# A change to a kernel

A Trainium2 kernel in Tile. Each change is traced through the code before it is run; then its result is given, and at the end why.

## The inputs

From the reference program:

~~~python
D_MODEL = 2048
BATCH = 1
SEQ = 256
DEPTH = 2
D_MIX = D_MODEL
A_HEADS = 4
A_HEAD_DIM = 128
A_QK_HALF = A_HEAD_DIM // 2
D_A = A_HEADS * A_HEAD_DIM
B_HEADS = 8
B_HEAD_DIM = 128
D_B = B_HEADS * B_HEAD_DIM
DILATED_PATTERNS = ((128, 1), (512, 4), (2048, 16))
D_C = D_MIX - D_A - D_B
CONV_WIDTH = 31
BLOCK = 128
N_BUCKETS = 32
MAX_DISTANCE = 2048
N_ATTN_HEADS = A_HEADS + B_HEADS
ALPHA = (2 * DEPTH) ** 0.25
BETA = (8 * DEPTH) ** -0.25
EPS = 1e-5
IN_SIZES = (D_A, D_A, D_A, D_A,
            D_B, D_B, D_B, D_B,
            D_C, D_C, D_C)
D_IN = sum(IN_SIZES)
IN_OFFSETS = [int(o) for o in np.cumsum(IN_SIZES)[:-1]]
kernel_name = "hymba_diff_dilated_conformer_deepnorm"
_drawn_inputs = setup_inputs
def setup_inputs(seed: int = 0) -> dict:
    key = jax.random.key(seed)
    ks = jax.random.split(key, 14)
    nrm = jax.random.normal
    return {
        "x": nrm(ks[0], (BATCH, SEQ, D_MODEL), jnp.float32),
        "w_in": nrm(ks[1], (DEPTH, D_MODEL, D_IN), jnp.float32) * D_MODEL ** -0.5,
        "diff_lambda": 0.1 * nrm(ks[2], (DEPTH, 4, A_QK_HALF), jnp.float32),
        "diff_head_gain": 1.0 + 0.02 * nrm(ks[3], (DEPTH, A_HEAD_DIM), jnp.float32),
        "conv_dw": nrm(ks[4], (DEPTH, CONV_WIDTH, D_C), jnp.float32) * CONV_WIDTH ** -0.5,
        "conv_b": 0.02 * nrm(ks[5], (DEPTH, D_C), jnp.float32),
        "conv_ln_g": 1.0 + 0.02 * nrm(ks[6], (DEPTH, D_C), jnp.float32),
        "conv_ln_b": 0.02 * nrm(ks[7], (DEPTH, D_C), jnp.float32),
        "conv_pw": nrm(ks[8], (DEPTH, D_C, D_C), jnp.float32) * D_C ** -0.5,
        "w_out": nrm(ks[9], (DEPTH, D_MIX, D_MODEL), jnp.float32) * (D_MIX ** -0.5 * BETA),
        "ln_g": 1.0 + 0.02 * nrm(ks[10], (DEPTH, D_MODEL), jnp.float32),
        "ln_b": 0.02 * nrm(ks[11], (DEPTH, D_MODEL), jnp.float32),
        "rel_bias": 0.5 * nrm(ks[12], (N_BUCKETS, N_ATTN_HEADS), jnp.float32),
    }
def setup_inputs(seed=0):
    import zlib
    import numpy as np
    out = dict(_drawn_inputs(seed))
    spreads = {}
    factors = {'diff_lambda': 2.93,
     'diff_head_gain': 32.122,
     'conv_b': 8.0,
     'conv_ln_g': 29.133,
     'conv_ln_b': 30.773}
    for name, (base, spread) in spreads.items():
        noise = np.random.default_rng([zlib.crc32(name.encode()), seed]).standard_normal(out[name].shape)
        drawn = base * np.exp(spread * noise) if base else spread * noise
        out[name] = __import__('jax').numpy.asarray(drawn.astype(out[name].dtype))
    for name, factor in factors.items():
        out[name] = (out[name] * factor).astype(out[name].dtype)
    return out
~~~

## The kernel

This version passes the check below.

~~~python
import math
from collections import deque
from contextlib import ExitStack
import concourse.bass as bass
import concourse.tile as tile
from concourse import mybir
from concourse._compat import with_exitstack
F32 = mybir.dt.float32
F32R = mybir.dt.float32r
AF = mybir.ActivationFunctionType
OP = mybir.AluOpType
AX = mybir.AxisListType
D = 2048
S = 256
DEPTH = 2
KT = D // 128
AH, BH = 4, 8
HD = 128
CW = 31
DC = 512
D_IN = 7680
NH = AH + BH
NB = 32
EPS = 1e-5
ALPHA = (2 * DEPTH) ** 0.25
LAM_INIT = [0.8 - 0.6 * math.exp(-0.3 * i) for i in range(DEPTH)]
OFF = dict(aq=0, ak=512, av=1024, ag=1536, bq=2048, bk=3072, bv=4096, bg=5120, cu=6144, cglu=6656, cg=7168)
NEG = -1e30
NREV = 384
N_RAW = 5
N_HI = 6
N_U4 = 9
SLACK = 1
N_WARM = 12
@with_exitstack
def kernel_body(
    ctx: ExitStack,
    tc: tile.TileContext,
    x: bass.AP,
    xt: bass.AP,
    w_in: bass.AP,
    w_out: bass.AP,
    conv_pw: bass.AP,
    chan: bass.AP,
    diff_lambda: bass.AP,
    ln_g: bass.AP,
    ln_b: bass.AP,
    rel_bias: bass.AP,
    onehot: bass.AP,
    rowmask: bass.AP,
    ident_in: bass.AP,
    out: bass.AP,
):
    nc = tc.nc
    const = ctx.enter_context(tc.tile_pool(name="const", bufs=1))
    wp = ctx.enter_context(tc.tile_pool(name="wp", bufs=1))
    big = ctx.enter_context(tc.tile_pool(name="big", bufs=1))
    work = ctx.enter_context(tc.tile_pool(name="work", bufs=1))
    dram = ctx.enter_context(tc.tile_pool(name="dram", bufs=1, space=bass.MemoryType.DRAM))
    psum = ctx.enter_context(tc.tile_pool(name="psum", bufs=1, space=bass.MemoryType.PSUM))
    ctx.enter_context(tc.manual_schedule())
    def acc_tile():
        return psum.tile([128, 4, 256], F32, tag="acc", name="acc", bufs=2)
    def aux_tile():
        return psum.tile([128, 512], F32, tag="aux", name="aux", bufs=4)
    def u4(name, dt=F32):
        return work.tile([128, 1024], dt, tag="u4", name=name, bufs=N_U4)
    def v4(t, n):
        return t.rearrange("p (a b) -> p a b", a=n)
    xx = big.tile([128, KT, 2, S], F32R, name="xx")
    xh, xl = xx[:, :, 0, :], xx[:, :, 1, :]
    yh = big.tile([128, KT, S], F32R, name="yh")
    yl = big.tile([128, KT, S], F32R, name="yl")
    bias = big.tile([128, NH, S], F32, name="bias")
    hpad = big.tile([128, 4, CW - 1 + S], F32, name="hpad")
    x_mid = dram.tile([S, D], F32, name="x_mid")
    rev_d = dram.tile([NH, NREV], F32, name="rev_d")
    ident = const.tile([128, 128], F32, name="ident")
    ones = const.tile([128, 128], F32, name="ones")
    chp = const.tile([128, DEPTH, 4 * (CW + 3) + 1], F32, name="chp")
    gain = const.tile([128, DEPTH], F32, name="gain")
    cwh = const.tile([128, DEPTH, 4 * CW], F32, name="cwh")
    lam = const.tile([128, DEPTH], F32, name="lam")
    mhalf = const.tile([128, 2], F32, name="mhalf")
    epst = const.tile([128, 1], F32, name="epst")
    groups = []
    class Stream:
        def __init__(self):
            self.nd = self.ns = self.rel = 0
            self.raw, self.hi, self.lo = {}, {}, {}
        def pump(self, slack=SLACK, limit=None):
            n = 0
            while self.ns < len(groups) and self.ns < self.rel + N_HI - slack:
                if limit is not None and n >= limit:
                    break
                self.dma(self.ns + 1)
                self.split()
                n += 1
            self.dma(self.ns + N_RAW - 1)
        def dma(self, upto):
            while self.nd < min(upto, len(groups)):
                src, shp = groups[self.nd]
                t = self.raw[self.nd] = wp.tile([128] + shp, F32, tag="raw", name="wraw", bufs=N_RAW)
                nc.sync.dma_start(out=t, in_=src)
                self.nd += 1
        def dma_part(self, g, i, eng):
            src, shp = groups[g]
            if i == 0:
                self.raw[g] = wp.tile([128] + shp, F32, tag="raw", name="wraw", bufs=N_RAW)
            eng.dma_start(out=self.raw[g][:, i], in_=src[:, i])
            self.nd = g + i
        def tiles(self, g):
            shp = groups[g][1]
            self.hi[g] = wp.tile([128] + shp, F32R, tag="hi", name="whi", bufs=N_HI)
            self.lo[g] = wp.tile([128] + shp, F32R, tag="lo", name="wlo", bufs=N_HI)
        def split_part(self, g, i):
            if i == 0:
                self.tiles(g)
            r, h, l = self.raw[g][:, i], self.hi[g][:, i], self.lo[g][:, i]
            nc.scalar.copy(h, r)
            if i == 1:
                self.raw.pop(g)
                self.ns = g + 1
            return lambda: nc.vector.tensor_tensor(l, r, h.bitcast(F32), OP.subtract)
        def split(self):
            g = self.ns
            r = self.raw.pop(g)
            self.tiles(g)
            h, l = self.hi[g], self.lo[g]
            nc.scalar.copy(h, r)
            nc.vector.tensor_tensor(l, r, h.bitcast(F32), OP.subtract)
            self.ns += 1
        def get(self, g):
            while self.ns <= g:
                self.dma(self.ns + 1)
                self.split()
            return self.hi[g], self.lo[g]
        def done(self, g):
            self.hi.pop(g)
            self.lo.pop(g)
            self.rel = g + 1
    st = Stream()
    def add_groups(src, c0, ncols, korder, kper):
        ids = []
        for i in range(0, len(korder), kper):
            k0 = korder[i]
            ap = src[k0 * 128:(k0 + kper) * 128, c0:c0 + ncols].rearrange("(k p) c -> p k c", p=128)
            ids.append(len(groups))
            groups.append((ap, [kper, ncols]))
        return ids
    KALL = list(range(KT))
    KOUT0 = [0, 1, 2, 3, 12, 13, 14, 15, 4, 5, 6, 7, 8, 9, 10, 11]
    plan = []
    for l in range(DEPTH):
        p = {}
        w = w_in[l]
        if l == 0:
            p["av"] = add_groups(w, OFF["av"], 512, KALL, 2)
        else:
            p["av0"] = add_groups(w, OFF["av"], 256, KALL, 4)
            p["av1"] = add_groups(w, OFF["av"] + 256, 256, KALL, 4)
        for c, o in (("cglu", 0), ("cu", 0), ("ag", 0), ("aq", 0), ("ak", 0),
                     ("bv", 0), ("bg", 0), ("bq", 0), ("bk", 0),
                     ("bv", 512), ("bg", 512), ("bq", 512), ("bk", 512), ("cg", 0)):
            if c == "bv":
                p[c, o // 512] = add_groups(w, OFF[c] + o, 512, KALL, 2)
            else:
                p[c, o // 512] = [add_groups(w, OFF[c] + o + 256 * j, 256, KALL, 4) for j in range(2)]
        p["pw"] = add_groups(conv_pw[l], 0, 512, list(range(4)), 2)
        for n in range(3):
            p["o", n] = add_groups(w_out[l], n * 512, 512, KOUT0 if n == 0 else KALL, 2)
        p["o3a"] = add_groups(w_out[l], 1536, 256, KALL, 4)
        p["o3b"] = add_groups(w_out[l], 1792, 256, KALL, 4)
        plan.append(p)
    ticks = deque()
    def tick():
        if ticks:
            for f in ticks.popleft():
                f()
    def at(i, f):
        while len(ticks) <= i:
            ticks.append([])
        ticks[i].append(f)
    def flush():
        while ticks:
            tick()
    def mm3(o, ah, al, bh, bl, start, stop, skip=False):
        nc.tensor.matmul(out=o, lhsT=ah, rhs=bh, start=start, stop=False, skip_group_check=skip)
        nc.tensor.matmul(out=o, lhsT=ah, rhs=bl, start=False, stop=False, skip_group_check=skip)
        nc.tensor.matmul(out=o, lhsT=al, rhs=bh, start=False, stop=stop, skip_group_check=skip)
    def half_w(ids, m2, nk=KT):
        acc = acc_tile().rearrange("p (b i) s -> p b i s", b=2)
        kper = nk // len(ids)
        for i, g in enumerate(ids):
            wh, wl = st.get(g)
            steps = [(kk, b) for kk in range(kper) for b in range(2)]
            for kk, b in steps:
                nc.tensor.matmul(out=acc[:, b], lhsT=wh[:, kk, b * 128:(b + 1) * 128], rhs=m2[:, i * kper + kk],
                                 start=i == kk == 0, stop=False, skip_group_check=True)
            tick()
            for kk, b in steps:
                nc.tensor.matmul(out=acc[:, b, 1], lhsT=wl[:, kk, b * 128:(b + 1) * 128],
                                 rhs=m2[:, i * kper + kk, 0], start=False,
                                 stop=i == len(ids) - 1 and kk == kper - 1, skip_group_check=True)
            st.done(g)
            tick()
            st.pump()
        return acc
    def chunk_w(ids, mh, ml, nk=KT):
        acc = acc_tile()
        k = 0
        for g in ids:
            wh, wl = st.get(g)
            for kk in range(nk // len(ids)):
                for b in range(4):
                    cs = slice(b * 128, (b + 1) * 128)
                    mm3(acc[:, b, :], wh[:, kk, cs], wl[:, kk, cs], mh[:, k, :], ml[:, k, :],
                        k == 0 and b % 2 == 0, k == nk - 1, skip=True)
                k += 1
                tick()
            st.done(g)
            st.pump()
        return acc
    def chunk_x(ids, mh, ml, korder, n=512, late=0):
        acc = acc_tile().rearrange("p (t a) b -> p t (a b)", t=2)
        i = 0
        for g in ids:
            wh, wl = st.get(g)
            for kk in range(KT // len(ids)):
                k = korder[i]
                if i < late:
                    for a, b in ((mh, wh), (ml, wh), (mh, wl)):
                        for t in range(2):
                            nc.tensor.matmul(out=acc[:, t, 0:n], lhsT=a[:, k, t * 128:(t + 1) * 128],
                                             rhs=b[:, kk, :], start=i == 0 and a is mh and b is wh, stop=False)
                else:
                    for t in range(2):
                        ts = slice(t * 128, (t + 1) * 128)
                        mm3(acc[:, t, 0:n], mh[:, k, ts], ml[:, k, ts], wh[:, kk, :], wl[:, kk, :],
                            i == 0, i == KT - 1)
                i += 1
                tick()
            st.done(g)
            st.pump()
        return acc
    def half_steps(ids, mh, ml, t, o, gi):
        ts = slice(t * 128, (t + 1) * 128)
        wh, wl = st.get(ids[gi])
        for i, (m, w) in enumerate(((mh, wh), (mh, wl), (ml, wh))):
            for kk in range(4):
                nc.tensor.matmul(out=o, lhsT=m[:, gi * 4 + kk, ts], rhs=w[:, kk, :],
                                 start=(gi == 0 and i == 0 and kk == 0), stop=(gi == 3 and i == 2 and kk == 3))
    def stage_y(kt, y):
        nc.scalar.copy(yh[:, kt, :], y)
        nc.vector.tensor_tensor(yl[:, kt, :], y, yh[:, kt, :].bitcast(F32), OP.subtract)
    def ytile():
        return work.tile([128, S], F32, tag="y", name="y", bufs=2)
    def b_head(h, q, k, v, g, t0):
        j = h % 4
        d = {}
        bh = AH + h
        def s0():
            p = d["ps"] = aux_tile()
            nc.tensor.matmul(out=p[:, 0:128], lhsT=q[:, j, 0:128], rhs=k[:, j, 0:128], start=True, stop=True)
            nc.tensor.matmul(out=p[:, 128:384], lhsT=q[:, j, 128:256], rhs=k[:, j, :], start=True, stop=True)
        def s1():
            s = d["s"] = work.tile([128, 768], F32, tag="s", name="s", bufs=3)
            m = d["m"] = work.tile([128, 16], F32, tag="st", name="st", bufs=4)
            p = d.pop("ps")
            nc.vector.tensor_tensor_reduce(s[:, 0:128], p[:, 0:128], bias[:, bh, 128:256], 1.0, -3e38,
                                           OP.add, OP.max, m[:, 0:1])
            nc.vector.tensor_tensor_reduce(s[:, 128:384], p[:, 128:384], bias[:, bh, :], 1.0, -3e38,
                                           OP.add, OP.max, m[:, 1:2])
            nc.vector.tensor_scalar(m[:, 2:4], m[:, 0:2], -1.0, None, OP.mult)
        def s2():
            s, m = d["s"], d["m"]
            nc.scalar.activation(s[:, 0:128], s[:, 0:128], AF.Exp, bias=m[:, 2:3], accum_out=m[:, 4:5])
            nc.scalar.activation(s[:, 128:384], s[:, 128:384], AF.Exp, bias=m[:, 3:4], accum_out=m[:, 5:6])
        def s3():
            s, m = d["s"], d["m"]
            nc.vector.reciprocal(m[:, 6:8], m[:, 4:6])
            nc.vector.tensor_scalar(s[:, 0:128], s[:, 0:128], m[:, 6:7], None, OP.mult)
            nc.vector.tensor_scalar(s[:, 128:384], s[:, 128:384], m[:, 7:8], None, OP.mult)
        def s4():
            s = d.pop("s")
            p = d["pt"] = aux_tile()
            for i in range(3):
                nc.tensor.transpose(p[:, i * 128:(i + 1) * 128], s[:, i * 128:(i + 1) * 128], ident)
        def s5():
            pt = d["pts"] = work.tile([128, 384], F32, tag="pt", name="pt", bufs=2)
            nc.scalar.copy(pt, d.pop("pt")[:, 0:384])
        def s6():
            pt = d.pop("pts")
            o = d["o"] = aux_tile()
            hs = slice(j * 128, (j + 1) * 128)
            nc.tensor.matmul(out=o[:, 0:256], lhsT=v[:, 0, hs], rhs=pt[:, 0:256], start=True, stop=False)
            nc.tensor.matmul(out=o[:, 128:256], lhsT=v[:, 1, hs], rhs=pt[:, 256:384], start=False, stop=True)
        def s7():
            y = d["y"] = ytile()
            nc.vector.scalar_tensor_tensor(y, d.pop("o")[:, 0:256], 0.5, g[:, j, :], OP.mult, OP.mult)
        def s8():
            stage_y(4 + h, d.pop("y"))
        for i, f in zip((0, 1, 3, 4, 6, 7, 9, 10, 12), (s0, s1, s2, s3, s4, s5, s6, s7, s8)):
            at(t0 + i, f)
    def a_head(l, h, q, k, v, g, t0):
        d = {}
        def s0():
            d["p"] = [aux_tile(), aux_tile()]
            for o, ts, n in ((0, slice(0, 128), 128), (128, slice(128, 256), 256)):
                for c in range(2):
                    cs = slice(64 * c, 64 * c + 64)
                    nc.tensor.matmul(out=d["p"][c][:, o:o + n], lhsT=q[cs, h, ts], rhs=k[cs, h, 0:n],
                                     start=True, stop=True)
        def s1():
            s = d["s"] = work.tile([128, 768], F32, tag="s", name="s", bufs=3)
            m = d["m"] = work.tile([128, 32], F32, tag="sa", name="sa", bufs=3)
            for c in range(2):
                nc.vector.tensor_tensor_reduce(s[:, c * 128:(c + 1) * 128], d["p"][c][:, 0:128],
                                               bias[:, h, 128:256], 1.0, -3e38, OP.add, OP.max, m[:, c:c + 1])
        def s2():
            s, m = d["s"], d["m"]
            p = d.pop("p")
            for c in range(2):
                nc.vector.tensor_tensor_reduce(s[:, 256 + c * 256:512 + c * 256], p[c][:, 128:384],
                                               bias[:, h, :], 1.0, -3e38, OP.add, OP.max, m[:, 2 + c:3 + c])
            nc.vector.tensor_scalar(m[:, 4:8], m[:, 0:4], -1.0, None, OP.mult)
        def ex(c):
            s, m = d["s"], d["m"]
            sl = slice(c * 128, (c + 1) * 128) if c < 2 else slice((c - 1) * 256, c * 256)
            nc.scalar.activation(s[:, sl], s[:, sl], AF.Exp, bias=m[:, 4 + c:5 + c], accum_out=m[:, 8 + c:9 + c])
        def s3():
            ex(0)
            ex(1)
        def s4():
            ex(2)
            ex(3)
        def s5():
            s, m = d["s"], d["m"]
            nc.vector.reciprocal(m[:, 12:16], m[:, 8:12])
            nc.vector.tensor_scalar(m[:, 16:20], m[:, 12:16], lam[:, l:l + 1], None, OP.mult)
            nc.vector.tensor_scalar(s[:, 128:256], s[:, 128:256], m[:, 17:18], None, OP.mult)
            nc.vector.tensor_scalar(s[:, 512:768], s[:, 512:768], m[:, 19:20], None, OP.mult)
        def s6():
            s, m = d["s"], d["m"]
            nc.vector.scalar_tensor_tensor(s[:, 0:128], s[:, 0:128], m[:, 12:13], s[:, 128:256],
                                           OP.mult, OP.subtract)
            nc.vector.scalar_tensor_tensor(s[:, 256:512], s[:, 256:512], m[:, 14:15], s[:, 512:768],
                                           OP.mult, OP.subtract)
        def s7():
            s = d.pop("s")
            p = d["pt"] = aux_tile()
            for i, o in enumerate((0, 256, 384)):
                nc.tensor.transpose(p[:, i * 128:(i + 1) * 128], s[:, o:o + 128], ident)
        def s8():
            pt = d["pts"] = work.tile([128, 384], F32, tag="pt", name="pt", bufs=2)
            nc.scalar.copy(pt, d.pop("pt")[:, 0:384])
        def s9():
            pt = d.pop("pts")
            o = d["o"] = aux_tile()
            hs = slice(h * 128, (h + 1) * 128)
            nc.tensor.matmul(out=o[:, 0:128], lhsT=pt[:, 0:128], rhs=v[:, 0, hs], start=True, stop=True)
            nc.tensor.matmul(out=o[:, 128:256], lhsT=pt[:, 128:256], rhs=v[:, 0, hs], start=True, stop=False)
            nc.tensor.matmul(out=o[:, 128:256], lhsT=pt[:, 256:384], rhs=v[:, 1, hs], start=False, stop=True)
        def s10():
            m, o = d["m"], d["o"]
            y = d["y"] = ytile()
            for t in range(2):
                nc.scalar.activation(y[:, t * 128:(t + 1) * 128], o[:, t * 128:(t + 1) * 128], AF.Square,
                                     accum_out=m[:, 20 + t:21 + t])
            nc.vector.tensor_scalar(m[:, 22:24], m[:, 20:22], 1.0 / HD, EPS, OP.mult, OP.add)
            nc.gpsimd.tensor_tensor(m[:, 24:26], m[:, 22:24], mhalf[:, 0:2], OP.pow)
        def s11():
            m, o, y = d["m"], d.pop("o"), d["y"]
            for t in range(2):
                nc.scalar.activation(y[:, t * 128:(t + 1) * 128], o[:, t * 128:(t + 1) * 128], AF.Copy,
                                     scale=m[:, 24 + t:25 + t])
        def s12():
            y = d.pop("y")
            p = d["yt"] = aux_tile()
            for t in range(2):
                nc.tensor.transpose(p[:, t * 128:(t + 1) * 128], y[:, t * 128:(t + 1) * 128], ident)
        def s13():
            y = d["y"] = ytile()
            nc.vector.scalar_tensor_tensor(y, d.pop("yt")[:, 0:256], gain[:, l:l + 1], g[:, h, :],
                                           OP.mult, OP.mult)
        def s14():
            stage_y(h, d.pop("y"))
        for i, f in zip((0, 1, 2, 4, 5, 7, 8, 10, 11, 13, 14, 16, 18, 19, 20),
                        (s0, s1, s2, s3, s4, s5, s6, s7, s8, s9, s10, s11, s12, s13, s14)):
            at(t0 + i, f)
    def whole(z, acc, scale=None):
        if scale is None:
            nc.scalar.copy(z, acc[:, :, 1])
            nc.vector.tensor_tensor(z, acc[:, :, 0], z, OP.add)
        else:
            nc.scalar.activation(z, acc[:, :, 1], AF.Copy, scale=scale)
            nc.vector.scalar_tensor_tensor(z, acc[:, :, 0], scale, z, OP.mult, OP.add)
    def gate(ids, m2, name):
        tv = v4(u4(name), 4)
        for j in range(2):
            z = tv[:, 2 * j:2 * j + 2, :]
            whole(z, half_w(ids[j], m2))
            d = {}
            def s0(z=z, d=d):
                d["t"] = work.tile([128, 768], F32, tag="s", name="s", bufs=3)[:, 0:512].rearrange(
                    "p (b s) -> p b s", b=2)
                nc.scalar.activation(d["t"], z, AF.Tanh, scale=0.5)
            def s1(z=z, d=d):
                nc.vector.scalar_tensor_tensor(z, d["t"], 1.0, z, OP.add, OP.mult)
            at(1, s0)
            at(2, s1)
        return tv
    def evac(ids, m2, name, scale=None):
        tv = v4(u4(name), 4)
        for j in range(2):
            whole(tv[:, 2 * j:2 * j + 2, :], half_w(ids[j], m2), scale)
        return tv
    def evac_v(acc, name):
        t = v4(u4(name), 2)
        nc.scalar.copy(t, acc)
        return t
    def conv_start(l, P):
        tg = v4(u4("tg"), 4)
        for j in range(2):
            z = tg[:, 2 * j:2 * j + 2, :]
            whole(z, half_w(P["cglu", 0][j], xx))
            nc.scalar.activation(z, z, AF.Tanh, scale=0.5)
        for j in range(2):
            z = hpad[:, 2 * j:2 * j + 2, CW - 1:]
            whole(z, half_w(P["cu", 0][j], xx))
            nc.vector.scalar_tensor_tensor(z, tg[:, 2 * j:2 * j + 2, :], 1.0, z, OP.add, OP.mult)
    def conv_taps(l, d):
        fs = []
        d["acc"] = v4(u4("cacc"), 4)
        def tap(b, j):
            a = d["acc"][:, b, :]
            h = hpad[:, b, j:j + S]
            w = cwh[:, l, b * CW + j:b * CW + j + 1]
            if j == 0:
                nc.vector.tensor_scalar(a, h, w, chp[:, l, 4 * CW + b:4 * CW + b + 1], OP.mult, OP.add)
            else:
                nc.vector.scalar_tensor_tensor(a, h, w, a, OP.mult, OP.add)
        for b in range(4):
            for j in range(CW):
                fs.append(lambda b=b, j=j: tap(b, j))
        return fs
    def conv_tail(l, d, t0):
        def s0():
            cs = d["cs"] = ytile()
            nc.vector.tensor_reduce(cs, d["acc"].rearrange("p b t -> p t b"), axis=AX.X, op=OP.add)
        def s1():
            p = d["mu"] = aux_tile()
            nc.tensor.matmul(out=p[:, 0:256], lhsT=ones, rhs=d.pop("cs"), start=True, stop=True)
        def s2():
            a = d["acc"]
            nc.vector.tensor_tensor(a, a, d.pop("mu")[:, None, 0:256].to_broadcast([128, 4, S]), OP.subtract)
        def s3():
            t = d["sq"] = v4(u4("csq"), 4)
            nc.scalar.activation(t, d["acc"], AF.Square)
        def s4():
            cs = d["cs"] = ytile()
            nc.vector.tensor_reduce(cs, d.pop("sq").rearrange("p b t -> p t b"), axis=AX.X, op=OP.add)
        def s5():
            p = d["var"] = aux_tile()
            cs = d.pop("cs")
            for t in range(2):
                nc.tensor.matmul(out=p[:, t:t + 1], lhsT=cs[:, t * 128:(t + 1) * 128], rhs=ones[:, 0:1],
                                 start=True, stop=True)
        def s6():
            m = d["m"] = work.tile([128, 16], F32, tag="st", name="st", bufs=4)
            nc.vector.tensor_scalar(m[:, 0:2], d.pop("var")[:, 0:2], EPS, None, OP.add)
            nc.gpsimd.tensor_tensor(m[:, 2:4], m[:, 0:2], mhalf, OP.pow)
        def s7a():
            p = d["r"] = aux_tile()
            m = d.pop("m")
            for t in range(2):
                nc.tensor.transpose(p[:, t * 128:(t + 1) * 128], m[:, 2 + t:3 + t].to_broadcast([128, 128]), ident)
        def s7():
            a = d["acc"]
            nc.vector.tensor_tensor(a, a, d.pop("r")[:, None, 0:256].to_broadcast([128, 4, S]), OP.mult)
        def s8():
            a = d["acc"]
            o = 4 * CW
            for b in range(4):
                nc.scalar.activation(a[:, b, :], a[:, b, :], AF.Identity, scale=chp[:, l, o + 4 + b:o + 5 + b],
                                     bias=chp[:, l, o + 8 + b:o + 9 + b])
        def s9():
            t = d["t"] = v4(u4("ct"), 4)
            nc.scalar.activation(t, d["acc"], AF.Tanh, scale=0.5)
        def s10():
            t = d["t"]
            nc.vector.scalar_tensor_tensor(t, t, 1.0, d.pop("acc"), OP.add, OP.mult)
        def s11():
            t = d.pop("t")
            hh = d["hh"] = v4(u4("hh", F32R), 4)
            hl = d["hl"] = v4(u4("hl", F32R), 4)
            nc.scalar.copy(hh, t)
            nc.vector.tensor_tensor(hl, t, hh.bitcast(F32), OP.subtract)
        for i, f in zip((0, 2, 3, 4, 5, 7, 8, 11, 12, 13, 14, 15, 16),
                        (s0, s1, s2, s3, s4, s5, s6, s7a, s7, s8, s9, s10, s11)):
            at(t0 + i, f)
    class Norm:
        def __init__(self, l):
            self.l = l
            self.r, self.gb = [], []
            self.bn = [work.tile([128, 8, 6], F32, tag=f"bn{t}", name="bn", bufs=1) for t in range(2)]
            self.m = [work.tile([128, 8], F32, tag=f"mv{t}", name="mv", bufs=1) for t in range(2)]
            self.src = x if l == 0 else x_mid
        def load(self, n):
            r = v4(u4("rt"), 2)
            self.r.append(r)
            nc.gpsimd.dma_start(out=r, in_=self.src[:, n * 512:(n + 1) * 512].rearrange("(t p) c -> p t c", p=128))
        def load_gb(self):
            for n in range(4):
                t = v4(u4("gb"), 2)
                self.gb.append(t)
                for i, a in enumerate((ln_g, ln_b)):
                    nc.gpsimd.dma_start(out=t[:, i, :], in_=bass.AP(tensor=a.tensor,
                                                                    offset=a.offset + self.l * D + n * 512,
                                                                    ap=[[0, 128], [1, 512]]))
        def add(self, t, h, ps):
            r = self.r[h // 2][:, t, (h % 2) * 256:(h % 2 + 1) * 256]
            nc.vector.scalar_tensor_tensor(r, r, ALPHA, ps, OP.mult, OP.add)
            nc.vector.bn_stats(self.bn[t][:, h, :], r)
        def aggr(self, t):
            m = self.m[t]
            nc.vector.bn_aggr(m[:, 0:2], self.bn[t])
            nc.vector.tensor_scalar(m[:, 2:3], m[:, 1:2], EPS, None, OP.add)
        def rstd(self, t):
            m = self.m[t]
            nc.gpsimd.tensor_tensor(m[:, 3:4], m[:, 2:3], mhalf[:, 0:1], OP.pow)
        def center(self, t, n):
            r = self.r[n][:, t, :]
            nc.vector.scalar_tensor_tensor(r, r, self.m[t][:, 0:1], self.gb[n][:, 0, :], OP.subtract, OP.mult)
        def scale(self, t, n):
            r = self.r[n][:, t, :]
            nc.scalar.activation(r, r, AF.Copy, scale=self.m[t][:, 3:4])
        def shift(self, t, n):
            r = self.r[n][:, t, :]
            nc.gpsimd.tensor_tensor(r, r, self.gb[n][:, 1, :], OP.add)
        def scale_shift(self, t, n):
            r = self.r[n][:, t, :]
            nc.vector.scalar_tensor_tensor(r, r, self.m[t][:, 3:4], self.gb[n][:, 1, :], OP.mult, OP.add)
        def store(self, eng, dst, t, n):
            eng.dma_start(out=dst[t * 128:(t + 1) * 128, n * 512:(n + 1) * 512], in_=self.r[n][:, t, :])
        def spread(self, t):
            m = self.m[t]
            nc.vector.bn_aggr(m[:, 0:2], self.bn[t])
            nc.scalar.activation(m[:, 5:6], m[:, 1:2], AF.Sqrt, bias=epst)
        def invert(self, t):
            m = self.m[t]
            nc.vector.reciprocal(m[:, 3:4], m[:, 5:6])
        def prepare(self):
            nc.scalar.activation(self.m[0][:, 5:6], epst, AF.Sqrt)
            self.gbrow = [stile(), stile()]
            for n in range(2):
                for i, a in enumerate((ln_g, ln_b)):
                    nc.gpsimd.dma_start(out=self.gbrow[n][i:i + 1, 0:512],
                                        in_=bass.AP(tensor=a.tensor, offset=a.offset + self.l * D + n * 512,
                                                    ap=[[0, 1], [1, 512]]))
                r = self.r[n][:, 1, :]
                nc.vector.tensor_tensor(r, r, self.gb[n][:, 0, :], OP.mult)
        def turn(self, t, n):
            p = self.p = getattr(self, "p", {})
            p[t, n] = aux_tile()
            for i in range(4):
                nc.tensor.transpose(p[t, n][:, i * 128:(i + 1) * 128], self.r[n][:, t, i * 128:(i + 1) * 128], ident)
        def split_hi(self, t, n):
            nc.scalar.copy(xh[:, n * 4:(n + 1) * 4, t * 128:(t + 1) * 128], v4(self.p[t, n], 4))
        def split_lo(self, t, n):
            sl = (slice(None), slice(n * 4, (n + 1) * 4), slice(t * 128, (t + 1) * 128))
            nc.vector.tensor_tensor(xl[sl], v4(self.p.pop((t, n)), 4), xh[sl].bitcast(F32), OP.subtract)
    xr = [v4(u4("xr"), 4) for i in range(4)]
    z = work.tile([128, 512], mybir.dt.bfloat16, tag="pt", name="z", bufs=2)
    nc.vector.memset(z, 0.0)
    wps = aux_tile()
    for i in range(N_WARM):
        nc.tensor.matmul(out=wps[:, 0:256], lhsT=z[:, 0:128], rhs=z[:, 0:256], start=True, stop=True)
    xparts = [(i, i + 1) for i in range(4)] + [(2 * i, 2 * i + 2) for i in range(2, 8)]
    for i, (a, b) in enumerate(xparts):
        nc.sync.dma_start(out=xr[a // 4][:, a % 4:a % 4 + b - a, :], in_=xt[:, a:b, :])
        if i < 4:
            st.dma_part(i // 2, i % 2, nc.sync if i else nc.scalar)
        else:
            st.dma(min(i - 1, N_RAW))
    def stile():
        return work.tile([128, 768], F32, tag="s", name="s", bufs=3)
    ohs, rm, dl = stile(), stile(), stile()
    nd = DEPTH * 4 * 64
    def load_small():
        nc.sync.dma_start(out=ohs[0:NB, 0:NREV], in_=onehot)
        nc.sync.dma_start(out=ohs[0:NB, NREV:NREV + NH], in_=rel_bias)
        nc.sync.dma_start(out=rm[0:NH, 0:NREV], in_=rowmask)
        nc.sync.dma_start(out=ident, in_=ident_in[0])
        nc.sync.dma_start(out=dl[:, 0:nd], in_=bass.AP(tensor=diff_lambda.tensor, offset=diff_lambda.offset,
                                                       ap=[[0, 128], [1, nd]]))
        nc.sync.dma_start(out=chp, in_=chan)
    nc.gpsimd.memset(ones, 1.0 / DC)
    nc.gpsimd.memset(mhalf, -0.5)
    nc.gpsimd.memset(epst, EPS)
    nc.gpsimd.memset(hpad[:, :, 0:CW - 1], 0.0)
    for i, (a, b) in enumerate(xparts):
        xs = xr[a // 4][:, a % 4:a % 4 + b - a, :]
        nc.scalar.copy(xh[:, a:b, :], xs)
        low = st.split_part(i // 2, i % 2) if i < 4 else None
        nc.vector.tensor_tensor(xl[:, a:b, :], xs, xh[:, a:b, :].bitcast(F32), OP.subtract)
        if low:
            low()
        else:
            st.pump(limit=1)
    st.pump()
    flips = []
    def setup_bias():
        p = aux_tile()
        nc.tensor.matmul(out=p[0:NH, 0:NREV], lhsT=ohs[0:NB, NREV:NREV + NH], rhs=ohs[0:NB, 0:NREV],
                         start=True, stop=True)
        r2 = stile()
        nc.vector.tensor_tensor(r2[0:NH, NREV - 1::-1], p[0:NH, 0:NREV], rm[0:NH, 0:NREV], OP.add)
        nc.gpsimd.dma_start(out=rev_d, in_=r2[0:NH, 0:NREV])
        for i in range(3):
            t = v4(u4("flip"), 4)
            flips.append(t)
            nc.gpsimd.dma_start(out=t, in_=bass.AP(tensor=rev_d.tensor, offset=rev_d.offset + 4 * i * NREV + 1,
                                                   ap=[[1, 128], [NREV, 4], [1, S]]))
    def setup_turn(i):
        for h in range(4):
            nc.vector.tensor_copy(bias[:, 4 * i + h, :], flips[i][:, h, S - 1::-1])
    def setup_small():
        dv = dl[:, 0:nd].rearrange("p (l a b d) -> p l a b d", l=DEPTH, a=2, b=2)
        pr = ytile()
        nc.vector.tensor_tensor(pr.rearrange("p (l a d) -> p l a d", l=DEPTH, a=2), dv[:, :, :, 0, :],
                                dv[:, :, :, 1, :], OP.mult)
        m = work.tile([128, 16], F32, tag="st", name="st", bufs=4)
        nc.vector.tensor_reduce(m[:, 0:4], pr.rearrange("p (a d) -> p a d", d=64), axis=AX.X, op=OP.add)
        nc.scalar.activation(m[:, 4:8], m[:, 0:4], AF.Exp)
        o = 4 * (CW + 3)
        for l in range(DEPTH):
            nc.vector.tensor_tensor(m[:, 8 + l:9 + l], m[:, 4 + 2 * l:5 + 2 * l], m[:, 5 + 2 * l:6 + 2 * l],
                                    OP.subtract)
            nc.vector.tensor_scalar(lam[:, l:l + 1], m[:, 8 + l:9 + l], LAM_INIT[l], None, OP.add)
            nc.vector.tensor_scalar(gain[:, l:l + 1], chp[:, l, o:o + 1], 1.0 - LAM_INIT[l], 0.5,
                                    OP.mult, OP.mult)
            nc.vector.tensor_scalar(cwh[:, l, :], chp[:, l, 0:4 * CW], 0.5, None, OP.mult)
    at(9, load_small)
    at(18, setup_bias)
    at(21, setup_small)
    for i in range(3):
        at(31 + 4 * i, lambda i=i: setup_turn(i))
    def enter(N, step):
        def norm(t, *ns):
            for n in ns:
                N.scale(t, n)
                N.shift(t, n)
        def split(t, n):
            N.split_hi(t, n)
            N.split_lo(t, n)
        N.aggr(0)
        N.rstd(0)
        N.center(0, 0)
        N.center(0, 1)
        st.pump(slack=0, limit=1)
        norm(0, 0, 1)
        N.center(0, 2)
        N.center(0, 3)
        norm(0, 2)
        N.turn(0, 0)
        N.split_hi(0, 0)
        norm(0, 3)
        N.turn(0, 1)
        N.split_hi(0, 1)
        N.add(1, 7, N.o3[1])
        N.split_lo(0, 0)
        N.split_lo(0, 1)
        N.aggr(1)
        N.rstd(1)
        step(0, 0)
        N.turn(0, 2)
        N.center(1, 0)
        norm(1, 0)
        split(0, 2)
        N.center(1, 1)
        st.pump(slack=0, limit=1)
        step(0, 1)
        N.turn(0, 3)
        norm(1, 1)
        split(0, 3)
        N.center(1, 2)
        N.center(1, 3)
        norm(1, 2, 3)
        step(0, 2)
        N.turn(1, 0)
        split(1, 0)
        step(0, 3)
        for gi in range(4):
            if gi < 3:
                N.turn(1, gi + 1)
                split(1, gi + 1)
            if gi == 0:
                st.pump(slack=0, limit=1)
            step(1, gi)
    def finish(N, ps):
        N.spread(0)
        N.center(0, 0)
        N.center(0, 1)
        N.invert(0)
        N.center(0, 2)
        N.center(0, 3)
        for n in range(3):
            N.scale(0, n)
            N.shift(0, n)
            N.store(nc.sync, out, 0, n)
        N.scale_shift(0, 3)
        N.store(nc.sync, out, 0, 3)
        p = [aux_tile() for n in range(2)]
        for n in range(2):
            nc.tensor.matmul(out=p[n], lhsT=ident, rhs=N.r[n][:, 1, :], start=True, stop=False)
        N.add(1, 7, ps)
        N.spread(1)
        m = N.m[1]
        nc.vector.tensor_scalar(m[:, 4:5], m[:, 0:1], -1.0, None, OP.mult)
        q = aux_tile()
        nc.tensor.transpose(q[0:2, 0:128], m[:, 4:6], ident)
        qs = ytile()
        nc.scalar.copy(qs[0:2, 0:128], q[0:2, 0:128])
        for n in range(2):
            nc.tensor.matmul(out=p[n], lhsT=qs[0:2, 0:128], rhs=N.gbrow[n][0:2, 0:512], start=False, stop=True)
        N.center(1, 2)
        N.invert(1)
        N.scale_shift(1, 2)
        N.center(1, 3)
        N.scale_shift(1, 3)
        for n in range(2):
            nc.scalar.activation(N.r[n][:, 1, :], p[n], AF.Copy, scale=m[:, 3:4])
        for n in (2, 0, 3, 1):
            N.store(nc.sync, out, 1, n)
    prev = None
    for l in range(DEPTH):
        P = plan[l]
        if l == 0:
            av = evac_v(chunk_x(P["av"], xh, xl, KALL, late=4), "av")
        else:
            avt = v4(u4("av"), 2)
            ot = {}
            def step(t, gi):
                if gi == 0:
                    ot[t] = acc_tile()[:, 0, :]
                half_steps(P["av0"], xh, xl, t, ot[t], gi)
                if t:
                    st.done(P["av0"][gi])
                    st.pump()
                if gi == 3:
                    nc.scalar.copy(avt[:, t, 0:256], ot[t])
            enter(prev, step)
            for t in range(2):
                for n in range(4):
                    prev.store(nc.gpsimd, x_mid, t, n)
            acc = chunk_x(P["av1"], xh, xl, KALL, 256)
            nc.scalar.copy(avt[:, :, 256:512], acc[:, :, 0:256])
            av = avt
        conv_start(l, P)
        cd = {}
        taps = conv_taps(l, cd)
        flush()
        i = 0
        for f in taps[:48]:
            at(i, f)
            i += 1
        for j, f in enumerate(taps[48:]):
            at(48 + int(j * 116 / 76), f)
        conv_tail(l, cd, 166)
        ag = gate(P["ag", 0], xx, "ag")
        aq = evac(P["aq", 0], xx, "aq", 1.0 / 8.0)
        ak = evac(P["ak", 0], xx, "ak")
        for h in range(AH):
            a_head(l, h, aq, ak, av, ag, 1 + 15 * h)
        sB = float(HD) ** -0.5
        for c in range(2):
            bv = evac_v(chunk_x(P["bv", c], xh, xl, KALL), "bv")
            bg = gate(P["bg", c], xx, "bg")
            bq = evac(P["bq", c], xx, "bq", sB)
            bk = evac(P["bk", c], xx, "bk")
            for h in range(4):
                b_head(4 * c + h, bq, bk, bv, bg, 1 + (15 if c == 0 else 6) * h)
        cg = gate(P["cg", 0], xx, "cg")
        acc = chunk_w(P["pw"], cd["hh"], cd["hl"], nk=4)
        for b in range(4):
            y = ytile()
            nc.vector.scalar_tensor_tensor(y, acc[:, b, :], 0.25, cg[:, b, :], OP.mult, OP.mult)
            stage_y(12 + b, y)
        N = Norm(l)
        for n in range(3):
            N.load(n)
            acc = chunk_x(P["o", n], yh, yl, KOUT0 if n == 0 else KALL)
            if n == 0:
                flush()
            for h in range(2):
                for t in range(2):
                    N.add(t, 2 * n + h, acc[:, t, h * 256:(h + 1) * 256])
        N.load(3)
        N.load_gb()
        acc = chunk_x(P["o3a"], yh, yl, KALL, 256)
        for t in range(2):
            N.add(t, 6, acc[:, t, 0:256])
        if l == DEPTH - 1:
            N.prepare()
        o3 = [acc_tile()[:, 0, :], None]
        for gi in range(4):
            half_steps(P["o3b"], yh, yl, 0, o3[0], gi)
        st.pump(slack=0)
        N.add(0, 7, o3[0])
        o3[1] = acc_tile()[:, 0, :]
        for gi in range(4):
            half_steps(P["o3b"], yh, yl, 1, o3[1], gi)
            st.done(P["o3b"][gi])
        if l < DEPTH - 1:
            prev = N
            N.o3 = o3
        else:
            finish(N, o3[1])
def _bucket(d):
    import numpy as np
    df = np.maximum(d, 1).astype(np.float32)
    large = 16 + (np.log(df / np.float32(16)) / np.float32(math.log(2048 / 16)) * np.float32(16)).astype(np.int32)
    return np.where(d < 16, d, np.minimum(large, NB - 1))
def _shape_consts():
    import numpy as np
    dist = 255 - np.arange(NREV)
    ok = dist >= 0
    dc = np.clip(dist, 0, 255)
    oh = np.zeros((NB, NREV), np.float32)
    oh[_bucket(dc)[ok], np.arange(NREV)[ok]] = 1.0
    cnt = (dc <= 128).astype(np.int64) + (dc % 4 == 0) + (dc % 16 == 0)
    rows = np.zeros((NH, NREV), np.float32)
    rows[:AH] = np.where(ok, 0.0, NEG)
    rows[AH:] = np.where(ok & (cnt > 0), np.log(np.maximum(cnt, 1)), NEG)
    return oh, rows, np.stack([np.eye(128), np.eye(128)[::-1]]).astype(np.float32)
def kernel(**inputs):
    import numpy as _np
    import concourse.bacc as _bacc
    import concourse.tile as _tile
    from concourse import mybir as _mybir
    from concourse.bass_utils import run_bass_kernel_spmd as _run
    a = {k: _np.ascontiguousarray(v) for k, v in inputs.items()}
    x = a["x"].reshape(S, D)
    xt = _np.ascontiguousarray(x.T.reshape(KT, 128, S).transpose(1, 0, 2))
    def chans(v):
        return v.reshape(DEPTH, 4, 128).transpose(2, 0, 1)
    dw = a["conv_dw"].reshape(DEPTH, CW, 4, 128).transpose(3, 0, 2, 1).reshape(128, DEPTH, 4 * CW)
    chan = _np.concatenate([dw, chans(a["conv_b"]), chans(a["conv_ln_g"]), chans(a["conv_ln_b"]),
                            a["diff_head_gain"].T.reshape(128, DEPTH, 1)], axis=2)
    oh, rows, eye = _shape_consts()
    feed = dict(x=x, xt=xt, w_in=a["w_in"], w_out=a["w_out"], conv_pw=a["conv_pw"], chan=chan,
                diff_lambda=a["diff_lambda"], ln_g=a["ln_g"], ln_b=a["ln_b"], rel_bias=a["rel_bias"],
                onehot=oh, rowmask=rows, ident=eye)
    nc = _bacc.Bacc("TRN2", target_bir_lowering=False, num_devices=1)
    arrays, args = {}, []
    for name, v in feed.items():
        v = _np.ascontiguousarray(v)
        arrays[f"in_{name}_dram"] = v
        args.append(nc.dram_tensor(f"in_{name}_dram", v.shape, _mybir.dt.from_np(v.dtype), kind="ExternalInput").ap())
    args.append(nc.dram_tensor("out_0_dram", (S, D), F32, kind="ExternalOutput").ap())
    with _tile.TileContext(nc) as tc:
        kernel_body(tc, *args)
    r = _run(nc, [arrays], core_ids=[0])
    return r.results[0]["out_0_dram"].reshape(1, S, D)
~~~

## The check

Each version is built for the chip and then run in the instruction-level simulator with its race detector on. The run must end, and the outputs must be finite and agree with the reference within bounds. A version can fail by a data race, a semaphore race, a deadlock, NaN or inf, wrong values, a read of memory that it has not written, or a refusal by the build. The simulator fills memory that was never written with NaN and refuses most reads of bytes that still belong to an earlier tile. Tile gives a tile its slot at its first write; tiles of one tag take their slots in the order in which the code first writes them, while other ready work may be reordered; a deadlock over slots is found when the kernel is built.

## Change 1, to the kernel above

~~~diff
--- before.py
+++ after.py
@@ -86,11 +86,11 @@
     groups = []
     class Stream:
         def __init__(self):
-            self.nd = self.ns = self.rel = 0
-            self.raw, self.hi, self.lo = {}, {}, {}
+            self.nd = self.ns = 0
+            self.raw, self.hi, self.lo, self.home = {}, {}, {}, {}
         def pump(self, slack=SLACK, limit=None):
             n = 0
-            while self.ns < len(groups) and self.ns < self.rel + N_HI - slack:
+            while self.ns < len(groups) and (self.ns in self.home or self.used() < N_HI - slack):
                 if limit is not None and n >= limit:
                     break
                 self.dma(self.ns + 1)
@@ -109,8 +109,13 @@
                 self.raw[g] = wp.tile([128] + shp, F32, tag="raw", name="wraw", bufs=N_RAW)
             eng.dma_start(out=self.raw[g][:, i], in_=src[:, i])
             self.nd = g + i
+        def used(self):
+            return sum(g not in self.home for g in self.hi)
         def tiles(self, g):
             shp = groups[g][1]
+            if g in self.home:
+                self.hi[g], self.lo[g] = self.home[g]
+                return
             self.hi[g] = wp.tile([128] + shp, F32R, tag="hi", name="whi", bufs=N_HI)
             self.lo[g] = wp.tile([128] + shp, F32R, tag="lo", name="wlo", bufs=N_HI)
         def split_part(self, g, i):
@@ -138,7 +143,6 @@
         def done(self, g):
             self.hi.pop(g)
             self.lo.pop(g)
-            self.rel = g + 1
     st = Stream()
     def add_groups(src, c0, ncols, korder, kper):
         ids = []
@@ -169,9 +173,16 @@
         p["pw"] = add_groups(conv_pw[l], 0, 512, list(range(4)), 2)
         for n in range(3):
             p["o", n] = add_groups(w_out[l], n * 512, 512, KOUT0 if n == 0 else KALL, 2)
-        p["o3a"] = add_groups(w_out[l], 1536, 256, KALL, 4)
-        p["o3b"] = add_groups(w_out[l], 1792, 256, KALL, 4)
+        if l < DEPTH - 1:
+            p["o3a"] = add_groups(w_out[l], 1536, 256, KALL, 4)
+            p["o3b"] = add_groups(w_out[l], 1792, 256, KALL, 4)
+        else:
+            p["o3"] = add_groups(w_out[l], 1536, 512, KALL, 2)
         plan.append(p)
+    flat = xx.rearrange("p k i s -> p (k i s)")
+    for i, g in enumerate(plan[-1]["o3"][:4]):
+        st.home[g] = [flat[:, (2 * i + j) * 1024:(2 * i + j + 1) * 1024].rearrange("p (k c) -> p k c", k=2)
+                      for j in range(2)]
     ticks = deque()
     def tick():
         if ticks:
@@ -250,6 +261,14 @@
             for kk in range(4):
                 nc.tensor.matmul(out=o, lhsT=m[:, gi * 4 + kk, ts], rhs=w[:, kk, :],
                                  start=(gi == 0 and i == 0 and kk == 0), stop=(gi == 3 and i == 2 and kk == 3))
+    def o_steps(g, t, o, cols):
+        ts = slice(t * 128, (t + 1) * 128)
+        k0 = 2 * (g - plan[-1]["o3"][0])
+        wh, wl = st.get(g)
+        for i, (m, w) in enumerate(((yh, wh), (yh, wl), (yl, wh))):
+            for kk in range(2):
+                nc.tensor.matmul(out=o, lhsT=m[:, k0 + kk, ts], rhs=w[:, kk, cols], start=k0 + kk + i == 0,
+                                 stop=k0 + kk == KT - 1 and i == 2)
     def stage_y(kt, y):
         nc.scalar.copy(yh[:, kt, :], y)
         nc.vector.tensor_tensor(yl[:, kt, :], y, yh[:, kt, :].bitcast(F32), OP.subtract)
@@ -698,19 +717,20 @@
             if gi == 0:
                 st.pump(slack=0, limit=1)
             step(1, gi)
+    def finish_first(N):
+        N.spread(0)
+        for n in range(4):
+            N.center(0, n)
+            if n == 0:
+                N.invert(0)
+        for n in range(4):
+            if n % 2:
+                N.scale_shift(0, n)
+            else:
+                N.scale(0, n)
+                N.shift(0, n)
+            N.store(nc.sync, out, 0, n)
     def finish(N, ps):
-        N.spread(0)
-        N.center(0, 0)
-        N.center(0, 1)
-        N.invert(0)
-        N.center(0, 2)
-        N.center(0, 3)
-        for n in range(3):
-            N.scale(0, n)
-            N.shift(0, n)
-            N.store(nc.sync, out, 0, n)
-        N.scale_shift(0, 3)
-        N.store(nc.sync, out, 0, 3)
         p = [aux_tile() for n in range(2)]
         for n in range(2):
             nc.tensor.matmul(out=p[n], lhsT=ident, rhs=N.r[n][:, 1, :], start=True, stop=False)
@@ -798,11 +818,26 @@
                     N.add(t, 2 * n + h, acc[:, t, h * 256:(h + 1) * 256])
         N.load(3)
         N.load_gb()
+        if l == DEPTH - 1:
+            o = acc_tile().rearrange("p (t a) b -> p t (a b)", t=2)
+            for g in P["o3"]:
+                o_steps(g, 0, o[:, 0, :], slice(0, 512))
+                st.pump()
+            for h in range(2):
+                N.add(0, 6 + h, o[:, 0, h * 256:(h + 1) * 256])
+            finish_first(N)
+            for h in range(2):
+                o = acc_tile()[:, 0, :]
+                for g in P["o3"]:
+                    o_steps(g, 1, o, slice(h * 256, (h + 1) * 256))
+                if h == 0:
+                    N.add(1, 6, o)
+                    N.prepare()
+            finish(N, o)
+            break
         acc = chunk_x(P["o3a"], yh, yl, KALL, 256)
         for t in range(2):
             N.add(t, 6, acc[:, t, 0:256])
-        if l == DEPTH - 1:
-            N.prepare()
         o3 = [acc_tile()[:, 0, :], None]
         for gi in range(4):
             half_steps(P["o3b"], yh, yl, 0, o3[0], gi)
@@ -812,11 +847,8 @@
         for gi in range(4):
             half_steps(P["o3b"], yh, yl, 1, o3[1], gi)
             st.done(P["o3b"][gi])
-        if l < DEPTH - 1:
-            prev = N
-            N.o3 = o3
-        else:
-            finish(N, o3[1])
+        prev = N
+        N.o3 = o3
 def _bucket(d):
     import numpy as np
     df = np.maximum(d, 1).astype(np.float32)
~~~

### Trace

1. Hunks in order.
 - `Stream.__init__` and `pump`: `rel` goes, `home` comes, and the split limit becomes `self.used()` over live non-home groups.
 - `tiles`: a home group takes views of `xx` instead of slots of tags `hi`/`lo`. `done` loses `rel`.
 - The plan: the last layer gets `p["o3"]`, 8 groups of [2,512], in place of `o3a`/`o3b`. `st.home` maps its first four to `xx` blocks.
 - `o_steps`: new matmul walk into a PSUM `acc` slice.
 - `finish_first`: the row-half 0 tail moves out of `finish`.
 - Main loop: a last-layer branch with `break`. `prepare` moves later, and `prev = N; N.o3 = o3` becomes unconditional.

2. Is `used()` the same limit as before for ordinary groups? The old test was `ns < rel + 6 - slack`, so `ns - rel` below 5. Groups are split and finished in order, and `hi` holds exactly the groups from `rel` to `ns - 1`. In the opening, `split_part` adds group g at i=0 and sets `ns = g + 1` at i=1, and `pump` is first called after groups 0 and 1 are complete. Thus `len(hi) = ns - rel`. In layer 0, `o3b` is released only in the second pass, with 4 live; `pump(slack=0)` then allows up to 6, as before. The limits coincide.

3. Do the home views fit and have the right shape? `xx` is [128,16,2,256], or 8192 elements per partition. Group i, part j takes `(2*i+j)*1024` to the next 1024: i=0,j=0 gives 0..1023; i=1,j=1 gives 3072..4095; i=3,j=1 gives 7168..8191. The eight blocks are disjoint and end exactly at the tile's end. `"p (k c) -> p k c", k=2` gives [128,2,512], the shape of `raw`. The dtype is F32R, so `nc.scalar.copy(h, r)` writes the type the matmul reads, and `h.bitcast(F32)` is taken on an access pattern as it is on `xh` slices. ScalarE and VectorE write SBUF legally. `wh, wl = st.get(g)` receives `hi[g], lo[g]`, set from the two-item list.

4. Can a split into `xx` overwrite layer 1's input while still needed? The last readers of `xx` are the `half_w(ids[j], m2)` matmuls of `gate(P["cg", 0], xx, "cg")`. After them come 2 groups of `pw` and 24 of `("o", 0..2)`, then `o3`. `pump` reaches `o3[0]` only after splitting `("o",2)[7]`, with at most 5 non-home groups live, so the current group is then about `("o",2)[2]` or later. Every `xx` read has been traced by then. The views belong to the tracked tile `xx`, so Tile orders the write-after-read from TensorE to ScalarE and VectorE. `x_mid` supplies the residual, and `split_hi`/`split_lo` run only in `enter`, before. The overwrite is closed.

5. Do the slots run out, as no `o3` group is ever `done`? Home groups use none. Groups `o3[4..7]` take four of the six `hi` and four of the six `lo` slots. While `("o",2)[7]` is live it adds one, total 5. Here `pump` admits a non-home group only when `used() < 5`; `get` splits any that remain, and the total after `("o",2)` is 4. The `raw` tag still rotates through 5, each freed by its split; `dma(self.ns + 4)` stops at `len(groups)`. No slot wait is circular, and all `o3` splits are traced in the first `o_steps` pass, so later passes find the entries still in the dicts.

6. Is the arithmetic of `o_steps` complete? `k0 = 2*(g - o3[0])`: 0 first, 8 for g=4, 14 last. `start` holds only for k0=kk=i=0, which is the first matmul issued. `stop` holds at k0=14, kk=1, i=2, the last issued. The three products are yh·wh, yh·wl, yl·wh, and row `k0 + kk` matches weight row block `kk` since the groups were added in `KALL` order. `yh` and `yl` are fully staged: `flush()` at n=0 and the four `stage_y(12 + b, y)` calls precede.

7. PSUM banks. An `acc` tile is 4 KiB, two banks. `o[:, 0, :]` after the rearrange is 512 fp32, exactly one 2 KiB bank; the Trainium skill's PSUM page limits a matmul output to one bank. The t=1 passes write `acc_tile()[:, 0, :]`, 256 columns, each in its own tile. Could two open groups share a bank and clear each other's written-bits? Each `start` group stops before the next begins in that slot, and the two slots lie in different banks. The third tile reuses the first's slot; its reads, `N.add(0, 6 + h, ...)`, are traced earlier, so TensorE waits for VectorE. Those reads cover only written columns.

8. Row half 0. `add(0,6)` and `add(0,7)` fill `bn[0]` rows 6 and 7; rows 0..5 came in the n loop. `finish_first` runs `spread(0)`, writing mean in 0:2 and the root in column 5, then `invert(0)` writes column 3 before any scale. Loop: n=0 and 2 use `scale` plus `shift`, n=1 and 3 use `scale_shift`; each r is centered with gain once. `store` follows the last write for each n, covering rows 0..127 and all 2048 columns.

9. Does the later `prepare` corrupt anything? It writes `self.m[0][:, 5:6]`, now after the true root was placed there. The reader is `reciprocal(m[:, 3:4], m[:, 5:6])` in `invert(0)`, traced earlier; the write waits for it, and nothing reads column 5 of `m[0]` later. `scale` reads column 3. `prepare` also multiplies `r[0]` and `r[1]`, half t=1, by the gain; their statistics h=0..3 were taken in the n loop. `add(1,6)` and `add(1,7)` touch `r[3]`, not premultiplied, and `center(1,3)` applies its gain later.

10. `finish` then reads what `prepare` supplied: `gbrow[n][0:2, 0:512]` is written by the two DMAs, `gb` by `load_gb`. `p` and `q` need three of four `aux` banks. The seeds r·g, then −mean·g + root·b, scaled by 1/root, give the norm. `N.add(1, 7, ps)` receives the h=1 tile with columns 256..511 of the chunk, matching its r slice.

11. Queue cycles? Gpsimd has the `gb` loads, two shifts, then the `gbrow` loads; the `u4` write order is unchanged, with 4 `rt` and 4 `gb` of 9. The `s` tag has 3 slots, its earlier users finished. VectorE's `prepare` products precede `finish`'s identity matmuls. No instruction waits for a later one. `break` leaves only the final iteration, and layer 0 still sets `prev` and `o3`.

12. No step found a fault. The riskiest new access is the weight split into `xx`; it is closed by program order, at least 23 groups after the last `cg` read could stand ahead of it, and by tracking on the same tile. The second is column 5 of `m[0]`, closed by `invert(0)` standing before `prepare`. The forecast is a pass.

Verdict before the run: it passes the check (chance of passing: 90 in 100).

### Result

The version passed the check. It also gave the right result on a Trainium2 chip.

## Why change 1 passed

A near version deadlocked:

~~~text
DeadlockException: Deadlock detected!
Tile whi_8235 (needed by I-8237, InstTensorCopy from kernel.py::135) is waiting for a slot of tag 'hi' of pool 'wp' (bufs=6); all of that tag's slots are held by whi_8126, whi_8144, whi_8162, whi_8180, whi_8198, whi_8231.
If the tiles on a line above must be live at the same time, raise bufs= for their tag or give some of them another tag.
  line 895, in kernel: with _tile.TileContext(nc) as tc:
~~~

From that version to this one:

~~~diff
--- before.py
+++ after.py
@@ -180,4 +180,8 @@
             p["o3"] = add_groups(w_out[l], 1536, 512, KALL, 2)
         plan.append(p)
+    flat = xx.rearrange("p k i s -> p (k i s)")
+    for i, g in enumerate(plan[-1]["o3"][:4]):
+        st.home[g] = [flat[:, (2 * i + j) * 1024:(2 * i + j + 1) * 1024].rearrange("p (k c) -> p k c", k=2)
+                      for j in range(2)]
     ticks = deque()
     def tick():
@@ -816,9 +820,4 @@
         N.load_gb()
         if l == DEPTH - 1:
-            flat = xx.rearrange("p k i s -> p (k i s)")
-            for i, g in enumerate(P["o3"][:4]):
-                st.home[g] = [flat[:, (2 * i + j) * 1024:(2 * i + j + 1) * 1024].rearrange("p (k c) -> p k c", k=2)
-                              for j in range(2)]
-        if l == DEPTH - 1:
             o = acc_tile().rearrange("p (t a) b -> p t (a b)", t=2)
             for g in P["o3"]:
~~~

The easiest place to break is the slot count of tag `hi`, because no `o3` group is ever passed to `done`. Six slots carry eight groups only if at least two of them already sit in `st.home` when `tiles` runs for them; here the first four do. The code decides this: `if g in self.home:` is tested once, at the split.

The splits come early. After `done` of `("o",2)[2]`, `pump` splits `("o",2)[7]` and then all four home groups into `xx`. The next four `done` calls each admit one of `o3[4..7]`. At most five slots are held, four at the end. By then the last `xx` reader, `gate(P["cg", 0], xx, "cg")`, stands earlier in the code, and the views belong to `xx`, so the overwrite is ordered after it.

The near version filled `st.home` only after the n loop. By then `pump` had put `o3[0..4]` into five slots. Registering them late freed nothing, yet `used()` stopped counting `o3[0..3]` and returned 1. The `pump` after the first `o_steps` therefore took the sixth slot for `o3[5]` and asked for a seventh. The message shows this: six holders and `whi_8235` waiting, likely `o3[6]`, with `whi_8231` likely `o3[5]`. Moving the registration to just after the plan loop prevents it.

The trace in hindsight. The forecast was right. Step 5 decided it: home groups use no slot, and `o3[4..7]` hold four. It took for granted that `home` is filled before the first `o3` split; the trace never tested that moment, which is what the near version got wrong.

Step 5 is false in "all `o3` splits are traced in the first `o_steps` pass": all eight are split earlier, inside `chunk_x` for `("o",2)`, the last after `done` of `("o",2)[6]`. Step 12 is false in "at least 23 groups": 2 `pw`, 16 of `("o",0)` and `("o",1)`, and 3 of `("o",2)` make 21 groups finished before the first home split.

The simulator pass settles the `xx` overwrite there; the chip run gave the right result.

To carry over. When a prefetching stream gets an alternative home for some groups, check that the home is registered before the prefetch can first split those groups, and that the live count still equals the slots really held.
